# Forward pass of a hybrid model with attention, retention and recurrent blocks

A Trainium2 kernel in Tile, and a series of changes to it. Each change is traced through the code, then its result is given.

The kernel runs two `attn` and `ffn` layers, then an `even` and an `odd` block, on 512 tokens of width 1024. Activations lie in SBUF with features on partitions and time along the free dimension; most dense products split both operands into a high and a low F32R part and accumulate three matmuls per block in PSUM. Inside `attn`, an RWKV branch, a retention branch (`ret_qk`, `ret_gv`, `ret_head`, `ret_post`) and an MLA branch are written as Python generators, and their outputs gather in `mix` for the output projection. Tiles take slots by tag from pools opened for the whole kernel or for one phase, and the framework derives all semaphores from the reads and writes of each tile.

## The inputs

The reference program's inputs, by name, type and shape:

~~~text
x: float32 [1, 512, 1024]
positions: int32 [1, 512]
attn_norm: float32 [2, 1024]
w_in: float32 [2, 1024, 2592]
w_out: float32 [2, 1024, 1024]
rw_mu: float32 [2, 896]
rw_w0: float32 [2, 256]
rw_w2: float32 [2, 32, 256]
rw_a0: float32 [2, 256]
rw_a2: float32 [2, 32, 256]
rw_g2: float32 [2, 64, 256]
rw_k_k: float32 [2, 256]
rw_k_a: float32 [2, 256]
rw_r_k: float32 [2, 4, 64]
rw_gn_w: float32 [2, 256]
rw_gn_b: float32 [2, 256]
rw_v0: float32 [1, 256]
rw_v1: float32 [1, 256, 32]
rw_v2: float32 [1, 32, 256]
mla_q_norm: float32 [2, 384]
mla_kv_norm: float32 [2, 256]
mla_w_q_up: float32 [2, 384, 768]
mla_w_kv_up: float32 [2, 256, 1024]
ffn_norm: float32 [2, 1024]
w_gate_up: float32 [2, 1024, 5632]
w_down: float32 [2, 2816, 1024]
final_norm: float32 [1024]
even_norm_pre_2: float32 [1, 1024]
even_norm_post_2: float32 [1, 1024]
even_w_in_2: float32 [1, 1024, 6144]
rg_conv_w_2: float32 [1, 4, 1024]
rg_conv_b_2: float32 [1, 1024]
rg_gate_w_2: float32 [1, 2, 2, 8, 128, 128]
rg_gate_b_2: float32 [1, 2, 2, 8, 128]
rg_lambda_2: float32 [1, 2, 1024]
sc_conv_w_2: float32 [1, 3, 1024]
even_w_out_2: float32 [1, 2048, 1024]
odd_norm_pre_2: float32 [1, 1024]
odd_norm_post_2: float32 [1, 1024]
odd_w_in_2: float32 [1, 1024, 3104]
gla_w_gate_lr_2: float32 [1, 2, 16, 512]
gla_b_gate_2: float32 [1, 2, 512]
gla_norm_g_2: float32 [1, 256]
odd_w_out_2: float32 [1, 1024, 1024]
~~~

## The kernel

This version passes the check below. Parts that the changes do not touch are left out, as marked.

~~~python
import math
import numpy as np
import concourse.bass as bass
from concourse import mybir
F32 = mybir.dt.float32
F32R = mybir.dt.float32r
BF16 = mybir.dt.bfloat16
I32 = mybir.dt.int32
AF = mybir.ActivationFunctionType
ALU = mybir.AluOpType
AX = mybir.AxisListType
PSUM = bass.MemoryType.PSUM
DRAM = bass.MemoryType.DRAM
P = 128
T = 512
D = 1024
NB = T // P
KD = D // P
L2 = 2
DFF = 2816
NF = DFF // P
CH = 64
NCH = T // CH
UNIT = 1024
EPS = 1e-6
TWO_PI = 2.0 * math.pi
PI2_HI = 6.28125
PI2_MID = float(np.float32(TWO_PI - PI2_HI))
PI2_LO = float(np.float32(TWO_PI - PI2_HI - PI2_MID))
MAGIC = 12582912.0
WPRI = 300
EPRI = 300
CPRI = 500
WEAVE = 1.8
VAT = (1, 4, 7, 11)
QAT = 8
VDELAY = 1
QAHEAD = 4
RPOST = 4
MSCB = ("pa", "pr", "pa", "pr")
MOB = "pd"
POSTB = "pr"
QSCALE = 96 ** -0.5
SPRI = 600
KEPT = {"X": 16, "H": 8, "N": 3}
VECS = []
for _l in range(L2):
    VECS += [(f"attn_norm{_l}", 8), (f"ffn_norm{_l}", 8), (f"mu{_l}", 7), (f"w0{_l}", 2),
             (f"a0{_l}", 2), (f"k_k{_l}", 2), (f"k_a{_l}", 2), (f"r_k{_l}", 2),
             (f"gn_w{_l}", 2), (f"gn_b{_l}", 2), (f"q_norm{_l}", 3), (f"kv_norm{_l}", 2)]
VECS += [("v0", 2), ("final_norm", 8), ("even_pre", 8), ("even_post", 8), ("conv_w", 32),
         ("conv_b", 8), ("gate_b", 32), ("lam", 16), ("sc_w", 24), ("odd_pre", 8),
         ("b_gate", 8), ("gla_norm", 2)]
VOFF, NV = {}, 0
for _n, _c in VECS:
    VOFF[_n] = NV
    NV += _c
CONS = [("ident", 128), ("oblk", 128), ("cen", 128), ("sel", 128), ("mg", 128),
        ("causal", 128), ("hind", 2), ("onesd", 1), ("one384", 1), ("one256", 1),
        ("hind64", 2), ("rop", 3), ("scan0", 512)]
COFF, NC_ = {}, 0
for _n, _c in CONS:
    COFF[_n] = NC_
    NC_ += _c
def _constants():
    c = np.zeros((P, NC_), np.float32)
    def put(name, a):
        a = np.asarray(a, np.float32).reshape(P, -1)
        c[:, COFF[name]:COFF[name] + a.shape[1]] = a
    i = np.arange(P)
    put("ident", np.eye(P))
    blk = (i[:, None] // 64 == i[None, :] // 64).astype(np.float32)
    put("oblk", blk)
    put("cen", np.eye(P) - blk / 64.0)
    sel = np.zeros((P, P))
    for m in range(P):
        sel[m % 32, m] = sel[32 + m % 32, m] = 96 ** 0.5
    put("sel", sel)
    j64 = i % 64
    strict = j64[:, None] < j64[None, :]
    incl = j64[:, None] <= j64[None, :]
    put("mg", np.where(i[None, :] < 64, strict, incl))
    put("causal", np.where(i[None, :] > i[:, None], -1e30, 0.0))
    odd = np.concatenate([i[:, None] <= i[None, :], i[:, None] >= i[None, :],
                          np.tile(np.arange(T) % P != 0, (P, 1))], 1).astype(np.float32)
    put("hind", i[:, None] // 64 == np.arange(2)[None, :])
    put("hind64", (i[:, None] // 64 == np.arange(2)[None, :]) / 64.0)
    put("onesd", np.full((P, 1), 1.0 / D))
    put("one384", np.full((P, 1), 1.0 / 384))
    put("one256", np.full((P, 1), 1.0 / 256))
    inv64 = 10000.0 ** (-np.arange(0, 64, 2, dtype=np.float32) / np.float32(64))
    inv32 = 10000.0 ** (-np.arange(0, 32, 2, dtype=np.float32) / np.float32(32))
    put("rop", np.stack([inv64[i % 32], inv32[i % 16], np.where(i % 32 < 16, math.pi / 2, 0.0)], 1))
    t = np.arange(T)
    put("scan0", np.tile((t % CH != 0), (P, 1)))
    gam = 1.0 - 2.0 ** (-5.0 - np.arange(4, dtype=np.float64))
    dif = t[None, :] - i[:, None]
    dec = np.stack([np.where(dif >= 0, g ** np.maximum(dif, 0), 0.0) * 0.125 for g in gam], 1)
    xi = np.zeros((2, 2, 32, 16, 32), np.float32)
    for half in range(2):
        for ii in range(16):
            xi[half, :, :, ii, 16 * half + ii] = 1.0
    return c, np.ascontiguousarray(dec.transpose(1, 0, 2).astype(np.float32)), xi.reshape(P, T), odd
def _fm(w):
    k, n = w.shape
    return np.ascontiguousarray(w.reshape(k // P, P, n // P, P).transpose(2, 1, 0, 3)).reshape(n // P, P, k)
def _layout(inp):
    a = {k: np.asarray(v) for k, v in inp.items()}
    out = {"xT": np.ascontiguousarray(a["x"][0].T), "pos": np.ascontiguousarray(a["positions"])}
    RW, RT = 896, 1024
    def cols(v):
        return np.ascontiguousarray(v.reshape(-1, P).T)
    vec = np.zeros((P, NV), np.float32)
    def put(name, v):
        v = cols(np.asarray(v).reshape(-1))
        vec[:, VOFF[name]:VOFF[name] + v.shape[1]] = v
    swap32 = np.concatenate([np.arange(16, 32), np.arange(16)])
    pk, q_up, kv_up, win, wout, wgu, wd = [], [], [], [], [], [], []
    for l in range(L2):
        for n, s in [("attn_norm", "attn_norm"), ("ffn_norm", "ffn_norm"), ("mu", "rw_mu"), ("w0", "rw_w0"),
                     ("a0", "rw_a0"), ("k_k", "rw_k_k"), ("k_a", "rw_k_a"), ("r_k", "rw_r_k"),
                     ("gn_w", "rw_gn_w"), ("gn_b", "rw_gn_b"), ("q_norm", "mla_q_norm"), ("kv_norm", "mla_kv_norm")]:
            put(f"{n}{l}", a[s][l])
        w = a["w_in"][l]
        c0 = RW + RT
# ... lines 126 to 128 left out
        u = _fm(np.concatenate(parts, 1))
        vv = w[:, RW + 512:RW + 768].reshape(2, 4, P, 256).transpose(0, 2, 1, 3).reshape(2, P, UNIT)
        win.append(np.concatenate([u, vv], 0))
        wo = a["w_out"][l]
        wo = np.concatenate([wo[256:512], wo[512:], wo[:256]], 0)
        wout.append(_fm(wo))
        gu = a["w_gate_up"][l].reshape(D, 2, NF, P).transpose(0, 2, 1, 3).reshape(D, 2 * DFF)
        wgu.append(_fm(gu))
        wd.append(_fm(a["w_down"][l]))
        pk.append(np.concatenate([a["rw_w2"][l], a["rw_a2"][l], a["rw_g2"][l]], 0))
        q = a["mla_w_q_up"][l].reshape(384, 8, 96)
        blocks = []
        for h in range(8):
            nope, rope = q[:, h, :64], q[:, h, 64:]
            order = [nope, rope, rope[:, swap32]] if h % 2 == 0 else [rope, rope[:, swap32], nope]
            blocks.append(np.concatenate(order, 1))
        qq = np.stack(blocks, 1).reshape(3, P, 8, P).transpose(2, 0, 1, 3).reshape(24, P, P)
        q_up.append(qq.reshape(8, 3, P, P).transpose(0, 2, 1, 3).reshape(8, P, 384))
        kv = a["mla_w_kv_up"][l].reshape(256, 8, 128)
        kn = kv[:, :, :64].reshape(2, P, 4, P).transpose(1, 2, 0, 3).reshape(P, UNIT)
        vn = kv[:, :, 64:].reshape(2, P, 512).transpose(1, 0, 2).reshape(P, UNIT)
        kv_up.append(np.stack([kn[:, :512], kn[:, 512:], vn[:, :512], vn[:, 512:]], 0))
    put("v0", a["rw_v0"][0])
    put("final_norm", a["final_norm"])
    put("even_pre", a["even_norm_pre_2"][0])
    put("even_post", a["even_norm_post_2"][0])
    put("conv_w", a["rg_conv_w_2"][0])
    put("conv_b", a["rg_conv_b_2"][0])
    put("gate_b", a["rg_gate_b_2"][0])
    put("lam", a["rg_lambda_2"][0])
    put("sc_w", a["sc_conv_w_2"][0])
    put("odd_pre", a["odd_norm_pre_2"][0])
    put("b_gate", a["gla_b_gate_2"][0])
    put("gla_norm", a["gla_norm_g_2"][0])
    out.update(vec=vec, win=np.stack(win), wout=np.stack(wout), wgu=np.stack(wgu), wd=np.stack(wd),
               pk=np.stack(pk), qup=np.stack(q_up), kvup=np.stack(kv_up))
    out["v1"] = np.ascontiguousarray(a["rw_v1"][0].reshape(2, P, 32).transpose(1, 0, 2))
    out["v2"] = np.ascontiguousarray(a["rw_v2"][0])
    ew = a["even_w_in_2"][0].reshape(D, 6, 8, P).transpose(0, 2, 1, 3).reshape(D, 6 * D)
    out["ewin"] = _fm(ew)
    gw = a["rg_gate_w_2"][0].reshape(4, 8, P, P).transpose(1, 2, 0, 3)
    out["egate"] = np.ascontiguousarray(gw).reshape(8, P, 512)
    eo = a["even_w_out_2"][0].reshape(2, 8, P, D).transpose(1, 0, 2, 3).reshape(2 * D, D)
    out["ewout"] = _fm(eo).reshape(8, P, 2, UNIT)
    ow = a["odd_w_in_2"][0]
    out["owqk"] = _fm(ow[:, :1024])
    out["owv"] = np.ascontiguousarray(ow[:, 1024:2048].reshape(4, 2, P, 2, 512).transpose(3, 0, 2, 1, 4)).reshape(8, P, UNIT)
    out["owr"] = _fm(ow[:, 2048:3072])
    out["owlr"] = np.ascontiguousarray(ow[:, 3072:].reshape(8, P, 32).transpose(1, 0, 2)).reshape(P, 256)
# ... lines 178 to 185 left out
class _Kernel:
    def __init__(self, tc, a, pools, dump=None):
        self.tc, self.nc, self.a = tc, tc.nc, a
        self.cp, self.wp, self.tp, self.sp, self.psd, self.dr = pools
        self.php, self.phb = None, {}
        self.dbanks, self.turn = ["pd"], 0
        self.dump = dump or (lambda name, ap: None)
    def t(self, name, tag, dt=F32):
        if tag in KEPT:
            return self.tp.tile([P, T], dt, tag=tag, name=name, bufs=KEPT[tag])
        return self.php.tile([P, T], dt, tag=tag, name=name, bufs=self.phb[tag])
    def phase(self, name, **tags):
        k = self
        class Scope:
            def __enter__(self):
                self.pool = k.tc.tile_pool(name=name, bufs=1)
                k.php, k.phb = self.pool.__enter__(), tags
            def __exit__(self, *e):
                return self.pool.__exit__(*e)
        return Scope()
    def s(self, name, n, dt=F32):
        return self.sp.tile([P, n], dt, tag=f"{name}{n}", name=name)
    def s1(self, name, n, dt=F32):
        return self.sp.tile([P, n], dt, tag=f"{name}{n}", name=name, bufs=1)
    def bank(self, tag, name):
        return self.psd.tile([P, T], F32, tag=tag, name=name, bufs=2)
    def pd(self, name="pd"):
        self.turn += 1
        return self.bank(self.dbanks[self.turn % len(self.dbanks)], name)
    def pa(self, name="pa"):
        return self.bank("pa", name)
    def pt(self, name="pt"):
        return self.bank("pt", name)
    def pr(self, name="pr"):
        return self.bank("pr", name)
    def vc(self, name, i=0):
        o = VOFF[name] + i
        return self.vec[:, o:o + 1]
    def vch(self, name, i=0):
        o = VOFF[name] + i
        return self.vech[:, o:o + 1]
    def co(self, name, lo=0, hi=None):
        n = dict(CONS)[name]
        o = COFF[name]
        return self.cst[:, o + lo:o + (n if hi is None else hi)]
    def tt(self, out, x, y, op, eng=None):
        (eng or self.nc.vector).tensor_tensor(out, x, y, op)
    def mul(self, out, x, y, eng=None):
        self.tt(out, x, y, ALU.mult, eng)
    def add(self, out, x, y, eng=None):
        self.tt(out, x, y, ALU.add, eng)
    def sub(self, out, x, y, eng=None):
        self.tt(out, x, y, ALU.subtract, eng)
    def ts(self, out, x, s1, s2=None, op0=ALU.mult, op1=ALU.add, eng=None):
        if s2 is None:
            (eng or self.nc.vector).tensor_scalar(out=out, in0=x, scalar1=s1, scalar2=None, op0=op0)
        else:
            (eng or self.nc.vector).tensor_scalar(out=out, in0=x, scalar1=s1, scalar2=s2, op0=op0, op1=op1)
    def stt(self, out, x, s, y, op0=ALU.mult, op1=ALU.mult, eng=None):
        (eng or self.nc.vector).scalar_tensor_tensor(out=out, in0=x, scalar=s, in1=y, op0=op0, op1=op1)
    def act(self, out, x, f=AF.Copy, **kw):
        self.nc.scalar.activation(out, x, f, **kw)
    def split(self, x, name, tag, tag2=None):
        hi = self.t(name + "h", tag, F32R)
        lo = self.t(name + "l", tag2 or tag, F32R)
        self.act(hi, x)
        self.sub(lo, x, hi.bitcast(F32))
        return hi, lo
    def wunit(self, src, n=UNIT):
        nc = self.nc
        raw = self.wp.tile([P, UNIT], F32, tag="wr", name="wr", bufs=2)
        hi = self.wp.tile([P, UNIT], F32R, tag="wh", name="wh")
        lo = self.wp.tile([P, UNIT], F32R, tag="wl", name="wl")
# ... lines 259 to 263 left out
    def wsmall(self, src, tag, n=T):
        raw = self.wp.tile([P, UNIT], F32, tag="wr", name="wsr", bufs=2)
        hi, lo = self.t("wsh", tag, F32R), self.t("wsl", tag, F32R)
        self.nc.sync.dma_start(out=raw[:, :n], in_=src)
        self.act(hi[:, :n], raw[:, :n])
        self.sub(lo[:, :n], raw[:, :n], hi[:, :n].bitcast(F32))
        return hi, lo
    def evac(self, out, ps, y):
        with self.tc.high_priority(EPRI):
            self.mul(out, ps, y)
    def mm(self, out, lhsT, rhs, start, stop):
        self.nc.tensor.matmul(out=out, lhsT=lhsT, rhs=rhs, start=start, stop=stop)
    def mm3(self, out, a, b, first, last):
        self.mm(out, a[0], b[0], first, False)
        self.mm(out, a[0], b[1], False, False)
        self.mm(out, a[1], b[0], False, last)
    def dense(self, ps, w, xs, koff=0, first=True, last=True):
        n = len(xs)
        for k in range(n):
            c = slice((koff + k) * P, (koff + k + 1) * P)
            self.mm3(ps, (w[0][:, c], w[1][:, c]), xs[k], first and k == 0, last and k == n - 1)
    def dense_fm(self, src, xs):
        ps = self.pd()
        w = self.first.pop(0) if self.first else self.wunit(src)
        self.dense(ps, w, xs)
        return ps
    def rsqrt(self, x, n, key, bias=0.0, floor=None):
        with self.tc.high_priority(CPRI):
            return self.rsqrt_(x, n, key, bias, floor)
# ... lines 293 to 310 left out
    def col_sums(self, ps, c0, sq, rhs, first=True, last=True):
        n = rhs.shape[-1]
        for tb in range(NB):
            self.mm(ps[:, c0 + tb * n:c0 + (tb + 1) * n], sq[:, tb * P:(tb + 1) * P], rhs, first, last)
    def spread(self, r, ps, tag, heads=1):
        rep = self.t("rep", tag)
        with self.tc.high_priority(CPRI):
            self.nc.vector.tensor_copy(
                rep[:].rearrange("p (a b) -> p a b", b=P // heads),
                r.unsqueeze(2).to_broadcast([P, NB * heads, P // heads]))
        for tb in range(NB):
            self.nc.tensor.transpose(ps[:, tb * P:(tb + 1) * P], rep[:, tb * P:(tb + 1) * P], self.ident)
        return ps
    def accumulate(self, acc, x, first, eng=None, **kw):
        if first:
            self.act(acc, x, AF.Square, **kw)
        else:
            sq = self.t("sq", "N")
            self.act(sq, x, AF.Square, **kw)
            self.add(acc, acc, sq, eng)
    def setup(self):
        nc, a, cp = self.nc, self.a, self.cp
        self.cst = cp.tile([P, NC_], F32, name="cst")
        self.vec = cp.tile([P, NV], F32, name="vec")
        self.h = [self.t("h", "H") for _ in range(KD)]
        self.first = []
        with self.tc.high_priority(1000):
            nc.scalar.dma_start(out=self.vec, in_=a["vec"])
            self.pi = cp.tile([P, P], I32, name="posi")
            nc.scalar.dma_start(out=self.pi, in_=a["pos"].rearrange("a (q t) -> (a q) t", t=P).unsqueeze(1).to_broadcast([NB, 32, P]))
            for k in range(KD):
                nc.sync.dma_start(out=self.h[k], in_=a["xT"][k * P:(k + 1) * P, :])
                if k in (0, 2):
                    self.first.append(self.wunit(a["win"][0, 6 - 2 * k]))
            nc.sync.dma_start(out=self.cst, in_=a["cst"])
        self.ident = self.co("ident")
        self.vech = cp.tile([P, NV], F32, name="vech")
        self.ts(self.vech, self.vec, 0.5)
        self.omu = cp.tile([P, 14], F32, name="omu")
        for l in range(L2):
            self.ts(self.omu[:, 7 * l:7 * l + 7], self.vec[:, VOFF[f"mu{l}"]:VOFF[f"mu{l}"] + 7], -1.0, 1.0)
        self.gfe = cp.tile([P, 8], F32, name="gfe")
        self.mul(self.gfe, self.vec[:, VOFF["final_norm"]:VOFF["final_norm"] + 8],
                 self.vec[:, VOFF["even_pre"]:VOFF["even_pre"] + 8])
        self.idb = cp.tile([P, P], BF16, name="idb")
        self.mskb = cp.tile([P, P], BF16, name="mskb")
    def softplus(self):
# ... lines 358 to 377 left out
        self.c4 = cp.tile([P, 16], F32, name="c4")
        self.stt(self.c4, q, 2.0, m, ALU.mult, ALU.add)
        self.ts(self.c4, self.c4, 4.0)
    def rope_angles(self):
# ... lines 382 to 408 left out
        self.rope = self.dr.tile([P, 5, P], F32, tag="rope", name="rope")
# ... lines 410 to 416 left out
        def rows(x, o, n):
            return x[o:o + n].rearrange("p (q t) -> p q t", t=P)
# ... lines 419 to 426 left out
    def prenorm(self, gname, half=False, hasty=False, before=None):
# ... lines 428 to 447 left out
        rT = self.sp.tile([P, NB], F32, tag="rT", name="rT")
        self.nc.vector.tensor_copy(rT, r)
        pb = self.spread(r, self.pa("spread"), "N")
        RB = self.sp.tile([P, T], F32, tag="RB", name="RB", bufs=1)
        self.act(RB, pb)
        RH = None
        if half:
            RH = self.php.tile([P, T], F32, tag="RH", name="RH", bufs=1)
            self.act(RH, pb, AF.Copy, scale=0.5)
        return xs, rT, RB, RH
    def head_rstd(self, sqs, ind, name, bank, tag, bias=0.0, floor=None):
        ps = bank(name)
        n = len(sqs)
        for p, sq in enumerate(sqs):
            self.col_sums(ps, p * 2 * NB, sq, ind)
        r = self.rsqrt(ps[:, :2 * NB * n], 2 * NB * n, name, bias, floor)
        yield
        for p in range(n):
            pb = self.spread(r[:, p * 2 * NB:(p + 1) * 2 * NB], bank("spread"), tag, 2)
            yield pb
    def c64(self, x, half):
        return x[:, half * 256:(half + 1) * 256].rearrange("p (c t) -> p c t", t=CH)
# ... lines 470 to 472 left out
        def proj(m):
            ps = self.dense_fm(self.a["win"][l, m], xs)
            raw = self.t("raw", "R")
            self.evac(raw, ps, RB)
            q = self.t("shift", "R")
            self.act(q, raw, AF.Copy, scale=self.omu[:, 7 * l + m:7 * l + m + 1])
            self.stt(q[:, 1:], raw[:, :T - 1], self.vc(f"mu{l}", m), q[:, 1:], ALU.mult, ALU.add)
            pj[m] = q
# ... lines 481 to 562 left out
    def rwkv_values(self, l, st):
        nc = self.nc
        vs = st["v"]
        if l == 0:
            self.vfirst = self.dr.tile([2, P, T], F32, tag="vf", name="vf")
# ... lines 568 to 591 left out
    def rwkv_scores(self, l, st):
        nc = self.nc
        s1 = self.dr.tile([2, 32, 32, 32], F32, tag="s1", name="s1")
# ... lines 595 to 654 left out
    def rwkv_inverse(self, l, st, eng):
        nc = self.nc
        asub = self.php.tile([P, 32, 32], F32, tag="asub", name="asub", bufs=1)
# ... lines 658 to 671 left out
        tt = self.php.tile([P, 32, CH], F32, tag="tt", name="tt", bufs=1)
        nc.gpsimd.memset(tt[32:64, :, 0:32], 0.0)
        s2 = self.dr.tile([P, 16, 32], F32, tag="s2", name="s2")
# ... lines 675 to 681 left out
        for g in range(4):
            n21 = self.php.tile([P, 256], F32, tag="q1k", name="n21", bufs=3)
            n3 = n21[:, :256].rearrange("p (c t) -> p c t", t=32)
            t11 = self.php.tile([P, 256], F32, tag="q1k", name="t11", bufs=3)
# ... lines 686 to 692 left out
            w = self.php.tile([P, 256], F32, tag="q1k", name="mrgw", bufs=3)
# ... lines 694 to 699 left out
    def rwkv_chunk(self, l, st, c):
# ... lines 701 to 704 left out
        UV, TT = st["uv"][c], st["tt"][c // 2]
        G = [[st["g"][c // 2][e][:, 2 * (c % 2) + p] for p in range(2)] for e in range(2)]
        M = st["m"]
        b = self.php.tile([P, 256], F32, tag="q1k", name="bsb", bufs=3)
        for e in range(2):
            sl = slice(64 * e, 64 * e + 64)
            ps = self.pr("bch")
            for p in range(2):
# ... lines 713 to 715 left out
                if M is not None:
                    self.mm(o, st["ar"][p][c // 4][sl, c % 4, 0], M[sl, p, :], False, True)
            nc.vector.tensor_copy(b[0:64, e * P:e * P + P], ps[0:64, :P])
        ps = self.pr("uch")
        for h in range(4):
            p, e = divmod(h, 2)
            self.mm(ps[0:64, h * 64:h * 64 + 64], TT[0:64, 4 * e + 2 * (c % 2) + p], b[0:64, e * P + p * 64:e * P + p * 64 + 64], True, True)
        nc.vector.tensor_copy(UV[0:64], ps[0:64, :256])
        if c < NCH - 1:
            ps = self.pr("mch")
# ... lines 726 to 729 left out
            Mn = self.sp.tile([P, 2, 64], F32, tag="mst", name="mst")
            for p in range(2):
                gm = st["gam"][p][:, c:c + 1]
                if M is None:
                    self.ts(Mn[:, p], ps[:, p * 64:p * 64 + 64], gm)
                else:
                    mg = self.sp.tile([P, 64], F32, tag=f"mg{p}", name="mg")
# ... lines 737 to 740 left out
        for h in range(4):
            p, e = divmod(h, 2)
            sl = slice(64 * e, 64 * e + 64)
            o = ps[sl, p * 64:p * 64 + 64]
            self.mm(o, UV[:, h * 64:h * 64 + 64], G[e][p][:, 64:128], True, M is None)
            if M is not None:
                self.mm(o, M[sl, p, :], st["ar"][p][c // 4][sl, c % 4, 1], False, True)
        for p in range(2):
            self.act(st["y"][p][:, c * CH:c * CH + CH], ps[:, p * 64:p * 64 + 64])
    def rwkv_post(self, l, st, mix):
        ycs, sqs = [], []
        for p in range(2):
            ps = self.pr("yc")
            self.mm(ps, self.co("cen"), st["y"][p], True, True)
            yc, sq = self.t("yc", "R"), self.t("ycsq", "R")
            self.act(yc, ps)
# ... lines 757 to 759 left out
            yield
        rstd = self.head_rstd(sqs, self.co("hind64"), "gnss", self.pr, "R", bias=64e-5)
        next(rstd)
        yield
        for p, pb in enumerate(rstd):
            self.mul(ycs[p], ycs[p], pb)
            yield
# ... lines 767 to 772 left out
            self.dump(f"ya{l}{p}", bo)
            mix.append(self.split(bo, "mx", "R"))
            yield
    def ret_qk(self, l, xs, RB, st):
        st.update(q=[], k=[], g=[], v=[])
        for m in range(4):
            ps = self.dense_fm(self.a["win"][l, 13 + m], xs)
            x = self.t("rx", "H")
            self.evac(x, ps, RB)
            yield
            sw = self.t("rsw", "M")
            for q in range(4):
                self.act(sw[32 * (q ^ 1):32 * (q ^ 1) + 32], x[32 * q:32 * q + 32])
            self.mul(x, x, self.rc)
            self.mul(sw, sw, self.rs)
            self.add(x, x, sw)
            st["q" if m < 2 else "k"].append(x)
    def ret_gv(self, l, xs, rT, RB, st):
        for m in range(2):
            ps = self.dense_fm(self.a["win"][l, 17 + m], xs)
            x, th = self.t("rg", "M"), self.t("rth", "M")
            self.evac(x, ps, RB)
            self.act(th, x, AF.Tanh, scale=0.5)
            self.stt(x, th, 1.0, x, ALU.add, ALU.mult)
            st["g"].append(x)
            yield
        w = [self.wunit(self.a["win"][l, 19 + i]) for i in range(2)]
        vt = [self.t("rv", "M") for _ in range(2)]
        for tb in range(NB):
            ps = self.pd()
            for k in range(KD):
                c = slice((k % 4) * 256, (k % 4) * 256 + 256)
                b = slice(tb * P, tb * P + P)
                ww = w[k // 4]
                self.mm3(ps[:, :256], (xs[k][0][:, b], xs[k][1][:, b]), (ww[0][:, c], ww[1][:, c]), k == 0, k == KD - 1)
            v = vt[tb // 2][:, (tb % 2) * 256:(tb % 2) * 256 + 256]
            self.act(v, ps[:, :256], AF.Copy, scale=rT[:, tb:tb + 1])
            st["v"].append(v)
            if tb % 2:
                yield
    def ret_head(self, l, st, h):
        p, e = divmod(h, 2)
        sl = slice(64 * e, 64 * e + 64)
        if e == 0:
            st["y"], st["sq"] = st.get("y", []) + [self.t("ry", "M")], st.get("sq", []) + [self.t("rsq", "M")]
        out = None
        decay = self.t("decay", "I")
        self.nc.sync.dma_start(out=decay, in_=self.a["decay"][h])
        for jb in range(NB):
            n = T - jb * P
            ps = self.pa("rsc")
            self.mm(ps[:, :n], st["k"][p][sl, jb * P:jb * P + P], st["q"][p][sl, jb * P:], True, True)
            s = self.t("rs", "X")
            self.mul(s[:, :n], ps[:, :n], decay[:, :n])
            if out is None:
                out = self.pt("ro")
            self.mm(out[:, jb * P:], st["v"][jb][:, p * P:p * P + P], s[:, :n], jb == 0, jb == NB - 1)
            yield
        self.act(st["y"][p][sl], out[sl])
        self.act(st["sq"][p][sl], out[sl], AF.Square)
    def ret_post(self, l, st, mix):
        rstd = self.head_rstd(st["sq"], self.co("hind64"), "rss", self.pt, "N", bias=EPS)
        next(rstd)
        yield
        for p, pb in enumerate(rstd):
            y = st["y"][p]
            self.mul(y, y, pb)
            self.stt(y, y, 0.5, st["g"][p])
            self.dump(f"yb{l}{p}", y)
            mix.append(self.split(y, "mx", "M"))
    def mla_proj(self, l, xs, RB):
        zs, accs = [], []
        for m in range(6):
            ps = self.dense_fm(self.a["win"][l, 7 + m], xs)
            z = self.t("mz", "M")
            self.evac(z, ps, RB)
            zs.append(z)
            yield
            if m in (0, 3):
                accs.append(self.t("macc", "N"))
            if m < 5:
                self.accumulate(accs[-1], z, m in (0, 3))
        ps = self.pt("mss")
        self.col_sums(ps, 0, accs[0], self.co("one384"))
        self.col_sums(ps, NB, accs[1], self.co("one256"))
        r = self.rsqrt(ps[:, :2 * NB], 2 * NB, "mla", EPS)
        st = {"q": [], "kv": []}
        pq = self.spread(r[:, :NB], self.pt("spread"), "N")
        for m in range(3):
            self.stt(zs[m], zs[m], self.vc(f"q_norm{l}", m), pq)
            st["q"].append(zs[m])
        pk = self.spread(r[:, NB:], self.pt("spread"), "N")
        for m in range(2):
            self.stt(zs[3 + m], zs[3 + m], self.vc(f"kv_norm{l}", m), pk)
            st["kv"].append(zs[3 + m])
        kr = self.t("krt", "M")
        self.mul(kr[0:64], zs[5][0:64], self.tq[1][0:64])
        ps = self.pt("kr")
        self.mm(ps, self.co("sel")[0:64], kr[0:64], True, True)
        kk = self.t("kr", "M")
        self.act(kk, ps)
        st["kr"] = kk
        return st
    def mla_latents(self, l, st):
        st["q"] = [self.split(z, "ql", "X") for z in st["q"]]
        st["kv"] = [self.split(z, "kvl", "X") for z in st["kv"]]
        st["wv"] = [self.wsmall(self.a["kvup"][l, 2 + k], "R") for k in range(2)]
        st["v"] = []
    def mla_v(self, l, st, tb):
        ps = self.pd()
        b = slice(tb * P, tb * P + P)
        for k in range(2):
            self.mm3(ps, (st["kv"][k][0][:, b], st["kv"][k][1][:, b]), st["wv"][k], k == 0, k == 1)
        v = self.t("mv", "H")
        with self.tc.high_priority(EPRI):
            self.act(v, ps)
        st["v"].append(v)
    def mla_keys(self, l, st, i):
# ... lines 891 to 895 left out
        for e in range(2):
            k = self.t("mk", "R")
            a, b = slice(64 * e, 64 * e + 64), slice(64 - 64 * e, 128 - 64 * e)
            with self.tc.high_priority(EPRI):
                self.act(k[a], ps[a])
            self.nc.gpsimd.tensor_copy(k[b], st["kr"][b])
# ... lines 902 to 913 left out
    def mla_scores(self, qk, qb):
# ... lines 915 to 917 left out
        ps = self.bank(MSCB[qb], "msc")
        self.mm(ps[:, :n], q[:, qb * P:n], k[:, :n], True, False)
        self.mm(ps[:, qb * P:n], self.idb, self.mskb, False, True)
        nm = self.s("mmax", 1)
        nc.vector.tensor_reduce(out=nm, in_=ps[:, :n], axis=AX.X, op=ALU.max, negate=True)
        pr = self.t("mp", "R")
        sm = self.s("msum", 1)
        self.act(pr[:, :n], ps[:, :n], AF.Exp, bias=nm, accum_out=sm)
        nc.vector.reciprocal(sm, sm)
        self.ts(pr[:, :n], pr[:, :n], sm)
        return pr
    def mla_values(self, l, st, h, prs, mix):
        nc = self.nc
        i, e = divmod(h, 2)
        sl = slice(64 * e, 64 * e + 64)
        if e == 0:
            mix.append((self.t("mxh", "M", F32R), self.t("mxl", "M", F32R)))
        pair = mix[-1]
        out, last = None, None
        for kb in range(NB + 1):
            if kb < NB:
                ps = self.pt("mpt")
                for qb in range(kb, NB):
                    nc.tensor.transpose(ps[:, qb * P:qb * P + P], prs[qb][:, kb * P:kb * P + P], self.ident)
                pt = self.t("mpt", "R")
                c = slice(kb * P, T)
                self.act(pt[:, c], ps[:, c])
            if last is not None:
                c0, p0 = last
                if out is None:
                    out = self.bank(MOB, "mo")
                self.mm(out[:, c0], st["v"][kb - 1][:, i * P:i * P + P], p0[:, c0], kb == 1, kb == NB)
            if kb < NB:
                last = (c, pt)
                yield
        mh, ml = pair
        self.act(mh[sl], out[sl])
        self.sub(ml[sl], out[sl], mh[sl].bitcast(F32))
        if e == 1:
            self.dump(f"yc{l}{i}", mh.bitcast(F32))
    def attn(self, l):
        nc = self.nc
        self.dbanks = ["pd"]
        self.pk = self.php.tile([P, 256], F32, tag="pk", name="pk", bufs=1)
        nc.sync.dma_start(out=self.pk, in_=self.a["pk"][l])
        if l > 0:
            self.v1 = self.php.tile([P, 2, 32], F32, tag="v1", name="v1", bufs=1)
            nc.sync.dma_start(out=self.v1, in_=self.a["v1"])
            self.v2 = self.php.tile([32, 256], F32, tag="v2", name="v2", bufs=1)
            nc.sync.dma_start(out=self.v2, in_=self.a["v2"])
        self.dbanks = ["pd", "pt"]
        xs, rT, RB, _ = self.prenorm(f"attn_norm{l}", hasty=l == 0)
        if l == 0:
            self.act(self.idb, self.ident)
            self.act(self.mskb, self.co("causal"))
            self.rope_angles()
        self.rope_tables()
        st = self.rwkv_front(l, xs, RB)
        self.dbanks = ["pd"]
        ya, mix = [], []
        def side():
            yield from self.rwkv_scores(l, st)
            yield from self.rwkv_inverse(l, st, self.nc.vector)
            for c in range(NCH):
                self.rwkv_chunk(l, st, c)
                yield
        def main():
            rst = {}
            yield from self.ret_qk(l, xs, RB, rst)
            mst = yield from self.mla_proj(l, xs, RB)
            yield from self.ret_gv(l, xs, rT, RB, rst)
            self.mla_latents(l, mst)
            heads = (x for h in range(4) for x in self.ret_head(l, rst, h))
            qk = None
            for i, _ in enumerate(heads):
                if i in VAT:
                    self.mla_v(l, mst, VAT.index(i))
                if i == QAT:
                    qk = self.mla_queries(l, mst, 0)
                if i % 4 == 3:
                    yield
            rpost = self.ret_post(l, rst, mix)
            next(rpost)
            yield
            for _ in rpost:
                pass
            keys = {0: qk}
            probs, vals, post = {}, [], iter(())
# ... lines 1006 to 1026 left out
        mix = mix + ya
        self.dbanks = ["pd", "pt", "pa", "pr"]
        src = self.a["xT"] if l == 0 else self.h_kept
        self.h = [self.t("h", "H") for _ in range(KD)]
        for m in range(KD):
            self.nc.sync.dma_start(out=self.h[m], in_=src[m * P:(m + 1) * P, :])
        for m in range(KD):
            ps = self.dense_fm(self.a["wout"][l, m], mix)
            self.add(self.h[m], ps, self.h[m])
            self.dump(f"hA{l}{m}", self.h[m])
    def ffn(self, l):
        self.dbanks = ["pd", "pt", "pr"]
        xs, rT, RB, RH = self.prenorm(f"ffn_norm{l}", half=True)
        for k0 in range(0, NF, 8):
            n = min(8, NF - k0)
            acts = []
            for m in range(k0, k0 + n):
                pg = self.dense_fm(self.a["wgu"][l, 2 * m], xs)
                z = self.t("fz", "Z")
                self.evac(z, pg, RB)
                th = self.t("fth", "Z")
                self.act(th, z, AF.Tanh, scale=0.5)
                self.stt(z, th, 1.0, z, ALU.add, ALU.mult)
                pu = self.dense_fm(self.a["wgu"][l, 2 * m + 1], xs)
                self.evac(th, pu, RH)
                self.mul(z, z, th)
                acts.append(self.split(z, "fa", "F"))
            for m in range(KD):
                ps = self.pd()
                self.dense(ps, self.wunit(self.a["wd"][l, m, :, k0 * P:(k0 + n) * P], n * P), acts)
                self.add(self.h[m], ps, self.h[m])
        if l == 0:
            self.h_kept = self.dr.tile([D, T], F32, tag="hk", name="hk")
        for m in range(KD):
            self.dump(f"hF{l}{m}", self.h[m])
            if l == 0:
                self.nc.sync.dma_start(out=self.h_kept[m * P:(m + 1) * P, :], in_=self.h[m])
    def even(self):
# ... lines 1065 to 1081 left out
        r = self.sp.tile([P, 2 * NB], F32, tag="r12", name="r12")
# ... lines 1083 to 1089 left out
        RB = self.sp.tile([P, T], F32, tag="RB", name="RB", bufs=1)
        self.act(RB, pb)
        pb = self.spread(r[:, :NB], self.pa("spread"), "N")
        RF = self.php.tile([P, T], F32, tag="RH", name="RH", bufs=1)
        self.act(RF, pb)
        mix = []
        def silu2(ps):
            z, th = self.t("ez", "D"), self.t("eth", "D")
            self.evac(z, ps, RB)
            self.act(th, z, AF.Tanh, scale=0.5)
            self.stt(z, th, 1.0, z, ALU.add, ALU.mult)
            return z
# ... lines 1102 to 1176 left out
        def post(m):
            self.stt(ys[m], ys[m], self.vc("even_post", m), pb)
            self.add(self.h[m], self.h[m], ys[m])
            self.dump(f"x3{m}", self.h[m])
        self.even_post = post
    def odd(self):
# ... lines 1183 to 1185 left out
        oc = self.php.tile([P, 768], F32, tag="oc", name="oc", bufs=1)
        nc.sync.dma_start(out=oc, in_=a["ocst"])
        mf, mb, scanp = oc[:, 0:P], oc[:, P:2 * P], oc[:, 2 * P:]
        raw = self.wp.tile([P, UNIT], F32, tag="wr", name="wr", bufs=2)
        nc.sync.dma_start(out=raw[:, :256], in_=a["owlr"])
        whi = self.wp.tile([P, UNIT], F32R, tag="wh", name="wh")
        wlo = self.wp.tile([P, UNIT], F32R, tag="wl", name="wl")
# ... lines 1193 to 1243 left out
        def gates():
            for i in range(KD):
                ps = self.dense_fm(a["owr"][i], xs)
                z, th = self.t("orz", "G"), self.t("orth", "S")
                self.evac(z, ps, RB)
                self.act(th, z, AF.Tanh, scale=0.5)
                self.stt(z, th, 1.0, z, ALU.add, ALU.mult)
                rg.append(z)
                yield
        def val(tb, h):
            return vts[tb][h // 2][:, (h % 2) * 256:(h % 2) * 256 + 256]
        qs, ks, kts, gam = {}, {}, {}, {}
        def decays():
            for h in range(4):
                for d in range(2):
# ... lines 1259 to 1269 left out
                    g = self.sp.tile([P, NB], F32, tag=f"ogam{d}{h}", name="ogam")
# ... lines 1271 to 1294 left out
        def bc(m, r, c):
            return m[r, c].unsqueeze(1).to_broadcast([r.stop - r.start, 4, 64])
# ... lines 1297 to 1361 left out
        def recurrence():
            for n in range(NB):
                scores(n)
                yield
            for hp in range(2):
                for d in range(2):
                    yield from states(hp, d)
            for h in range(4):
                yield from output(h)
        weave(values(), decays(), 1, self.tc)
        self.dbanks = ["pd", "pt"]
        weave(gates(), recurrence(), 2.4, self.tc)
        x3 = []
        for tb in range(NB):
            halves = []
            for n in range(2):
                ps = self.pa("ox3")
                for k in range(4):
                    nc.tensor.transpose(ps[:, k * P:k * P + P], self.h[4 * n + k][:, tb * P:tb * P + P], self.ident)
                x = self.t("ox3", "V")
                self.act(x, ps)
# ... lines 1383 to 1385 left out
        for n in range(2):
            nc.sync.dma_start(out=post[n], in_=a["opost"][:, n * T:n * T + T].to_broadcast([P, T]))
        self.dbanks = ["pd", "pt", "pr", "pa"]
        ws = []
        for g in ((0, 1), (2,), (3,)):
            pss = {(tb, n): self.pd() for tb in g for n in range(2)}
            for k, ns in [(k, (n,)) for n in range(2) for k in range(KD)] if g == (3,) else [(k, (0, 1)) for k in range(KD)]:
                if len(ws) <= k:
                    ws.append(self.wout(a["owout"][k], k))
                for tb in g:
                    b = slice(tb * P, tb * P + P)
                    for n in ns:
                        self.mm3(pss[tb, n], (mix[k][0][:, b], mix[k][1][:, b]), ws[k][n], k == 0, k == KD - 1)
            for tb in g:
                self.odd_out(tb, [pss[tb, 0], pss[tb, 1]], post, x3)
    def wout(self, src, k):
# ... lines 1402 to 1404 left out
        raw = self.wp.tile([P, UNIT], F32, tag="wr", name="wr", bufs=2)
        self.nc.sync.dma_start(out=raw, in_=src)
        out = []
        for n in range(2):
            c = slice(n * T, n * T + T)
            hi, lo = (self.t("wo", tag, F32R) for tag in (("L", "QS") if k < 7 else ("G", "G")))
            self.act(hi, raw[:, c])
            self.sub(lo, raw[:, c], hi.bitcast(F32))
            out.append((hi, lo))
        return out
    def odd_out(self, tb, pss, post, x3):
            nc, a = self.nc, self.a
            b = slice(tb * P, tb * P + P)
            ss = self.s("oss", 2)
            ys = []
            for n in range(2):
                junk, y = self.t("ojunk", "S"), self.t("oy", "K")
                self.act(junk, pss[n], AF.Square, accum_out=ss[:, n:n + 1])
                self.mul(y, pss[n], post[n])
                ys.append(y)
            s1 = self.s("oss1", 1)
            self.add(s1, ss[:, 0:1], ss[:, 1:2])
            self.ts(s1, s1, 1.0 / D)
            r = self.rsqrt(s1, 1, "o2", EPS)
            for n in range(2):
                y = ys[n]
                self.stt(y, y, r, x3[tb][n], ALU.mult, ALU.add)
                nc.sync.dma_start(out=a["out"][b, n * 512:n * 512 + 512], in_=y)
    def run(self):
        self.setup()
        for l in range(L2):
            with self.phase("attn", R=26, M=16, I=2):
                self.attn(l)
            with self.phase("ffn", F=40, Z=8):
                self.ffn(l)
        self.softplus()
        with self.phase("even", A=16, B=16, D=7, U=3, G=6, W=2):
            self.even()
        with self.phase("odd", Q=8, V=8, G=8, L=8, QS=8, K=8, S=3):
            self.odd()
def weave(main, side, rate, tc, pri=0):
    credit, done = 0.0, False
    for _ in main:
        credit += rate
        while credit >= 1.0 and not done:
            credit -= 1.0
            with tc.high_priority(pri):
                done = next(side, "end") == "end"
    if not done:
        for _ in side:
            pass
def _pools(tc):
    return (tc.tile_pool(name="cst", bufs=1), tc.tile_pool(name="wts", bufs=3), tc.tile_pool(name="tmp", bufs=1),
            tc.tile_pool(name="sml", bufs=2), tc.tile_pool(name="ps", bufs=1, space=PSUM),
            tc.tile_pool(name="dram", bufs=1, space=DRAM))
def _build(tc, a, dump=None, stop=None):
    from contextlib import ExitStack
    with ExitStack() as es:
        pools = [es.enter_context(p) for p in _pools(tc)]
        k = _Kernel(tc, a, pools, dump)
        if stop is None:
            k.run()
        else:
            stop(k)
def kernel(**inputs):
    import concourse.bacc as bacc
    from concourse.bass_utils import run_bass_kernel_spmd
    from concourse.tile import TileContext
    nc = bacc.Bacc("TRN2", target_bir_lowering=False, num_devices=1)
    arrays, aps = _layout(inputs), {}
    for name, v in arrays.items():
        aps[name] = nc.dram_tensor(name, v.shape, mybir.dt.from_np(v.dtype), kind="ExternalInput").ap()
    aps["out"] = nc.dram_tensor("out", (T, D), F32, kind="ExternalOutput").ap()
    with TileContext(nc) as tc:
        _build(tc, aps)
    r = run_bass_kernel_spmd(nc, [arrays], core_ids=[0])
    return r.results[0]["out"].reshape(1, T, D)
~~~

## The check

Each version is built for the chip and then run in the instruction-level simulator with its race detector on. The run must end, and the outputs must be finite and agree with the reference within bounds. A version can fail by a data race (a PSUM bank conflict among them), a semaphore race, a deadlock, NaN or inf, wrong values, a read of memory that it has not written, or a refusal by the build. The simulator fills memory that was never written with NaN and refuses most reads of bytes that still belong to an earlier tile. Tile gives a tile its slot at its first write; tiles of one tag take their slots in the order in which the code first writes them, while other ready work may be reordered; a deadlock over slots is found when the kernel is built.

## Change 1, to the kernel above

~~~diff
--- before.py
+++ after.py
@@ -56,7 +56,7 @@
     VOFF[_n] = NV
     NV += _c
 CONS = [("ident", 128), ("oblk", 128), ("cen", 128), ("sel", 128), ("mg", 128),
-        ("causal", 128), ("hind", 2), ("onesd", 1), ("one384", 1), ("one256", 1),
+        ("causal", 128), ("upper", 128), ("hind", 2), ("onesd", 1), ("one384", 1), ("one256", 1),
         ("hind64", 2), ("rop", 3), ("scan0", 512)]
 COFF, NC_ = {}, 0
 for _n, _c in CONS:
@@ -80,6 +80,7 @@
     strict = j64[:, None] < j64[None, :]
     incl = j64[:, None] <= j64[None, :]
     put("mg", np.where(i[None, :] < 64, strict, incl))
+    put("upper", i[:, None] <= i[None, :])
     put("causal", np.where(i[None, :] > i[:, None], -1e30, 0.0))
     odd = np.concatenate([i[:, None] <= i[None, :], i[:, None] >= i[None, :],
                           np.tile(np.arange(T) % P != 0, (P, 1))], 1).astype(np.float32)
@@ -94,13 +95,15 @@
     t = np.arange(T)
     put("scan0", np.tile((t % CH != 0), (P, 1)))
     gam = 1.0 - 2.0 ** (-5.0 - np.arange(4, dtype=np.float64))
-    dif = t[None, :] - i[:, None]
-    dec = np.stack([np.where(dif >= 0, g ** np.maximum(dif, 0), 0.0) * 0.125 for g in gam], 1)
+    dec = np.zeros((4, P, T))
+    for m in range(4):
+        g = gam[2 * (m % 2) + i // 64][:, None]
+        dec[m] = g ** (t - T // 2)[None, :] if m < 2 else 0.125 * g ** (T // 2 - t)[None, :]
     xi = np.zeros((2, 2, 32, 16, 32), np.float32)
     for half in range(2):
         for ii in range(16):
             xi[half, :, :, ii, 16 * half + ii] = 1.0
-    return c, np.ascontiguousarray(dec.transpose(1, 0, 2).astype(np.float32)), xi.reshape(P, T), odd
+    return c, dec.astype(np.float32), xi.reshape(P, T), odd
 def _fm(w):
     k, n = w.shape
     return np.ascontiguousarray(w.reshape(k // P, P, n // P, P).transpose(2, 1, 0, 3)).reshape(n // P, P, k)
@@ -785,7 +788,10 @@
                 self.act(sw[32 * (q ^ 1):32 * (q ^ 1) + 32], x[32 * q:32 * q + 32])
             self.mul(x, x, self.rc)
             self.mul(sw, sw, self.rs)
+            dec = self.t("rdec", "M")
+            self.nc.sync.dma_start(out=dec, in_=self.a["decay"][m])
             self.add(x, x, sw)
+            self.mul(x, x, dec)
             st["q" if m < 2 else "k"].append(x)
     def ret_gv(self, l, xs, rT, RB, st):
         for m in range(2):
@@ -810,26 +816,48 @@
             st["v"].append(v)
             if tb % 2:
                 yield
+    def ret_states(self, l, st):
+        st["R"] = []
+        for p in range(2):
+            ps, kt = self.pt("rkt"), self.t("rkt", "X")
+            for j in range(NB - 1):
+                self.nc.tensor.transpose(ps[:, j * P:j * P + P], st["k"][p][:, j * P:j * P + P], self.ident)
+            self.act(kt[:, :384], ps[:, :384])
+            ps = self.pa("rkv")
+            R = self.php.tile([P, 192], F32, tag=f"ret_r{p}", name="ret_r", bufs=1)
+            for j in range(NB - 1):
+                b = slice(j * P, j * P + P)
+                self.mm(ps[:, b], kt[:, b], st["v"][j][:, p * P:p * P + P], True, True)
+                for e in range(2):
+                    sl, c = slice(64 * e, 64 * e + 64), slice(64 * j, 64 * j + 64)
+                    new = ps[sl, j * P + 64 * e:j * P + 64 * e + 64]
+                    if j == 0:
+                        self.nc.vector.tensor_copy(R[sl, c], new)
+                    else:
+                        self.add(R[sl, c], new, R[sl, 64 * j - 64:64 * j])
+            st["R"].append(R)
     def ret_head(self, l, st, h):
         p, e = divmod(h, 2)
         sl = slice(64 * e, 64 * e + 64)
         if e == 0:
             st["y"], st["sq"] = st.get("y", []) + [self.t("ry", "M")], st.get("sq", []) + [self.t("rsq", "M")]
-        out = None
-        decay = self.t("decay", "I")
-        self.nc.sync.dma_start(out=decay, in_=self.a["decay"][h])
-        for jb in range(NB):
-            n = T - jb * P
-            ps = self.pa("rsc")
-            self.mm(ps[:, :n], st["k"][p][sl, jb * P:jb * P + P], st["q"][p][sl, jb * P:], True, True)
-            s = self.t("rs", "X")
-            self.mul(s[:, :n], ps[:, :n], decay[:, :n])
-            if out is None:
-                out = self.pt("ro")
-            self.mm(out[:, jb * P:], st["v"][jb][:, p * P:p * P + P], s[:, :n], jb == 0, jb == NB - 1)
-            yield
+        ps, out, s = self.pa("rsc"), self.pt("ro"), self.t("rs", "X")
+        k, q = st["k"][p], st["q"][p]
+        blocks = [slice(j * P, j * P + P) for j in range(NB)]
+        for b in blocks:
+            self.mm(ps[:, b], k[sl, b], q[sl, b], True, True)
+        yield
+        self.mul(s[:].rearrange("p (n t) -> p n t", t=P), ps[:].rearrange("p (n t) -> p n t", t=P),
+                 self.co("upper").unsqueeze(1).to_broadcast([P, NB, P]))
+        yield
+        for j, b in enumerate(blocks):
+            if j:
+                self.mm(out[sl, b], st["R"][p][sl, 64 * j - 64:64 * j], q[sl, b], True, False)
+            self.mm(out[sl, b], st["v"][j][:, h * 64:h * 64 + 64], s[:, b], j == 0, True)
+        yield
         self.act(st["y"][p][sl], out[sl])
         self.act(st["sq"][p][sl], out[sl], AF.Square)
+        yield
     def ret_post(self, l, st, mix):
         rstd = self.head_rstd(st["sq"], self.co("hind64"), "rss", self.pt, "N", bias=EPS)
         next(rstd)
@@ -987,6 +1015,7 @@
             mst = yield from self.mla_proj(l, xs, RB)
             yield from self.ret_gv(l, xs, rT, RB, rst)
             self.mla_latents(l, mst)
+            self.ret_states(l, rst)
             heads = (x for h in range(4) for x in self.ret_head(l, rst, h))
             qk = None
             for i, _ in enumerate(heads):
@@ -1433,7 +1462,7 @@
     def run(self):
         self.setup()
         for l in range(L2):
-            with self.phase("attn", R=26, M=16, I=2):
+            with self.phase("attn", R=26, M=15, I=2):
                 self.attn(l)
             with self.phase("ffn", F=40, Z=8):
                 self.ffn(l)
~~~

Retention is rewritten: decay tables scale q and k in `ret_qk`, `ret_states` builds prefix states `R`, `ret_head` masks only diagonal blocks with `upper`, and `M` drops to 15. Two things are to be checked: whether the scaled q and k, `upper` and `R` together give the reference's causal decayed sum, and whether 15 slots of `M` serve all its tiles with `rdec` added.

Row i of tile m belongs to head `2 * (m % 2) + i // 64`. The table gives q the factor g^(t-256) and k the factor 0.125·g^(256-j), whose product is 0.125·g^(t-j). `upper` keeps key i <= query t in a diagonal block. `ret_states` adds the kᵀv products of blocks 0 to 2 in turn, so `R[sl, 64 * j - 64:64 * j]` sums blocks 0 to j-1, and all 192 columns are written.

For j > 0 the `R` matmul starts `out[sl, b]` and the masked one adds; block 0 has the masked one alone. The Trainium skill's page "PSUM — Partial Sum Buffer" states that a starting matmul clears written-bits over the bank in the quadrants it writes, not data, so finished blocks survive later starts. Each earlier key counts once. `ret_head` yields four times, so sixteen steps still reach `VAT` and `QAT`.

One trip of `ret_qk` holds one `rsw` and one `rdec`. Of the printed `M` tiles, the second `rv` makes ten (five `mz`, `kr`, two `rg`, two `rv`), `ret_head` nine. Four `mx`, eight `mxh`/`mxl` and `kr` make thirteen, the largest printed set, within 15, and each reused slot was last read by code written earlier.

Verdict: it passes the check.

Result: the version passed the check.

## Change 2, on top of change 1

~~~diff
--- before.py
+++ after.py
@@ -80,7 +80,6 @@
     strict = j64[:, None] < j64[None, :]
     incl = j64[:, None] <= j64[None, :]
     put("mg", np.where(i[None, :] < 64, strict, incl))
-    put("upper", i[:, None] <= i[None, :])
     put("causal", np.where(i[None, :] > i[:, None], -1e30, 0.0))
     odd = np.concatenate([i[:, None] <= i[None, :], i[:, None] >= i[None, :],
                           np.tile(np.arange(T) % P != 0, (P, 1))], 1).astype(np.float32)
~~~

The line in `_constants` that fills the `upper` columns is removed, while the `CONS` entry and the read in `ret_head` stay. Two things are to be checked: whether every other constant still lies at the offset that `COFF` gives it, and whether the `upper` columns of `cst` hold the causal mask that `ret_head` multiplies into `s`.

`COFF` and `NC_` are computed by a loop over `CONS`, and the entry `("upper", 128)` is still there. `put` writes each constant at `COFF[name]`, and `co` reads at the same `COFF[name]`. Removing one `put` call moves no offset, so `ident`, `causal`, `hind` and the rest stay where their readers look.

`c` begins as `np.zeros((P, NC_), np.float32)`, and the removed line was the one that filled the 128 `upper` columns. They stay 0. The load of `cst` in `setup` still writes those columns, so the read is of written, finite bytes.

`ret_head` multiplies the four diagonal score blocks in `ps` by `self.co("upper")`, so `s` is 0 in all 512 columns. The matmul with `st["v"][j]` then contributes 0 to every block. Tokens 0 to 127 have no `R` term, so their retention output is exactly 0. Tokens 128 to 511 see only the keys of earlier blocks and lose every key of their own, including the token itself, whose undecayed weight is the largest. The values are finite and wrong.

Verdict: it gives wrong values.

Result: the version gave wrong values.

~~~text
output 0 (1, 512, 1024): relative error 7.389e-01 (under 2e-2 is asked for); farthest at (0, 473, 224): 3.056644916534424 for -3.4036061763763428
~~~

## Change 3, to the kernel above

This one passes the check and is taken as given; a later change starts from it.

~~~diff
--- before.py
+++ after.py
@@ -810,6 +810,26 @@
             st["v"].append(v)
             if tb % 2:
                 yield
+    def ret_states(self, l, st):
+        st["R"] = []
+        for p in range(2):
+            ps, kt = self.pt("rkt"), self.t("rkt", "X")
+            for j in range(NB - 1):
+                self.nc.tensor.transpose(ps[:, j * P:j * P + P], st["k"][p][:, j * P:j * P + P], self.ident)
+            self.act(kt[:, :384], ps[:, :384])
+            ps = self.pa("rkv")
+            R = self.php.tile([P, 192], F32, tag=f"ret_r{p}", name="ret_r", bufs=1)
+            for j in range(NB - 1):
+                b = slice(j * P, j * P + P)
+                self.mm(ps[:, b], kt[:, b], st["v"][j][:, p * P:p * P + P], True, True)
+                for e in range(2):
+                    sl, c = slice(64 * e, 64 * e + 64), slice(64 * j, 64 * j + 64)
+                    new = ps[sl, j * P + 64 * e:j * P + 64 * e + 64]
+                    if j == 0:
+                        self.nc.vector.tensor_copy(R[sl, c], new)
+                    else:
+                        self.add(R[sl, c], new, R[sl, 64 * j - 64:64 * j])
+            st["R"].append(R)
     def ret_head(self, l, st, h):
         p, e = divmod(h, 2)
         sl = slice(64 * e, 64 * e + 64)
~~~

## Change 4, on top of change 3

~~~diff
--- before.py
+++ after.py
@@ -56,7 +56,7 @@
     VOFF[_n] = NV
     NV += _c
 CONS = [("ident", 128), ("oblk", 128), ("cen", 128), ("sel", 128), ("mg", 128),
-        ("causal", 128), ("hind", 2), ("onesd", 1), ("one384", 1), ("one256", 1),
+        ("causal", 128), ("upper", 128), ("hind", 2), ("onesd", 1), ("one384", 1), ("one256", 1),
         ("hind64", 2), ("rop", 3), ("scan0", 512)]
 COFF, NC_ = {}, 0
 for _n, _c in CONS:
@@ -80,6 +80,7 @@
     strict = j64[:, None] < j64[None, :]
     incl = j64[:, None] <= j64[None, :]
     put("mg", np.where(i[None, :] < 64, strict, incl))
+    put("upper", i[:, None] <= i[None, :])
     put("causal", np.where(i[None, :] > i[:, None], -1e30, 0.0))
     odd = np.concatenate([i[:, None] <= i[None, :], i[:, None] >= i[None, :],
                           np.tile(np.arange(T) % P != 0, (P, 1))], 1).astype(np.float32)
@@ -94,13 +95,15 @@
     t = np.arange(T)
     put("scan0", np.tile((t % CH != 0), (P, 1)))
     gam = 1.0 - 2.0 ** (-5.0 - np.arange(4, dtype=np.float64))
-    dif = t[None, :] - i[:, None]
-    dec = np.stack([np.where(dif >= 0, g ** np.maximum(dif, 0), 0.0) * 0.125 for g in gam], 1)
+    dec = np.zeros((4, P, T))
+    for m in range(4):
+        g = gam[2 * (m % 2) + i // 64][:, None]
+        dec[m] = g ** (t - T // 2)[None, :] if m < 2 else 0.125 * g ** (T // 2 - t)[None, :]
     xi = np.zeros((2, 2, 32, 16, 32), np.float32)
     for half in range(2):
         for ii in range(16):
             xi[half, :, :, ii, 16 * half + ii] = 1.0
-    return c, np.ascontiguousarray(dec.transpose(1, 0, 2).astype(np.float32)), xi.reshape(P, T), odd
+    return c, dec.astype(np.float32), xi.reshape(P, T), odd
 def _fm(w):
     k, n = w.shape
     return np.ascontiguousarray(w.reshape(k // P, P, n // P, P).transpose(2, 1, 0, 3)).reshape(n // P, P, k)
@@ -785,7 +788,10 @@
                 self.act(sw[32 * (q ^ 1):32 * (q ^ 1) + 32], x[32 * q:32 * q + 32])
             self.mul(x, x, self.rc)
             self.mul(sw, sw, self.rs)
+            dec = self.t("rdec", "M")
+            self.nc.sync.dma_start(out=dec, in_=self.a["decay"][m])
             self.add(x, x, sw)
+            self.mul(x, x, dec)
             st["q" if m < 2 else "k"].append(x)
     def ret_gv(self, l, xs, rT, RB, st):
         for m in range(2):
@@ -1007,6 +1013,7 @@
             mst = yield from self.mla_proj(l, xs, RB)
             yield from self.ret_gv(l, xs, rT, RB, rst)
             self.mla_latents(l, mst)
+            self.ret_states(l, rst)
             heads = (x for h in range(4) for x in self.ret_head(l, rst, h))
             qk = None
             for i, _ in enumerate(heads):
@@ -1453,7 +1460,7 @@
     def run(self):
         self.setup()
         for l in range(L2):
-            with self.phase("attn", R=26, M=16, I=2):
+            with self.phase("attn", R=26, M=15, I=2):
                 self.attn(l)
             with self.phase("ffn", F=40, Z=8):
                 self.ffn(l)
~~~

The decay tables take a new form and scale q and k in `ret_qk`, `upper` is added, `attn` calls `ret_states`, and `M` drops to 15; `ret_head` keeps its text. Two things are to be checked: whether 15 slots of `M` suffice with `rdec` among their tiles, and whether `a["decay"][h]`, as `ret_head` multiplies it into `s`, gives the reference's masked weights.

In one trip of `ret_qk`, `rsw` ends at `self.add(x, x, sw)` and `rdec` at `self.mul(x, x, dec)`, so two of the printed `M` tiles are held. Of the printed tiles, the second `rv` makes ten with five `mz`, `kr` and two `rg`. The largest printed set is four `mx`, eight `mxh`/`mxl` and `kr`, thirteen. Fifteen slots suffice.

The new `dec[m]` holds g^(t-256) for m < 2 and 0.125·g^(256-t) otherwise, positive at every row and column. With these, q and k already carry 0.125·g^(t-j) into the scores. `ret_head` still loads `self.a["decay"][h]` and forms `s` by multiplying with `decay[:, :n]`, its only factor on the scores. Nothing there is 0 for key > query, `upper` is not read in `ret_head`, and the states in `R` are not used by it either.

Take head 0, query 10, key 100, both in block 0. The reference weight is 0. Here it is 0.125·0.96875^(-90) times `decay[100, 10]`, which is 0.984375^(-246): about 105. Future keys dominate early tokens, and past keys are scaled twice. The output is wrong.

Verdict: it gives wrong values.

Result: the version gave wrong values.

~~~text
output 0 (1, 512, 1024): relative error 7.532e-01 (under 2e-2 is asked for); farthest at (0, 13, 530): 3.927083969116211 for -3.454218626022339
~~~

## Change 5, to the kernel above

~~~diff
--- before.py
+++ after.py
@@ -1433,7 +1433,7 @@
     def run(self):
         self.setup()
         for l in range(L2):
-            with self.phase("attn", R=26, M=16, I=2):
+            with self.phase("attn", R=26, M=15, I=2):
                 self.attn(l)
             with self.phase("ffn", F=40, Z=8):
                 self.ffn(l)
~~~

The `attn` phase now gives tag `M` 15 slots where it had 16. Two things are to be checked: whether no point from `ret_qk` through `ret_gv` and `ret_head` needs more than 15 `M` tiles held at once, and whether the `mx`, `mxh` and `mxl` tiles of `ret_post` and `mla_values` get slots whose release does not depend on later work.

In `ret_qk` each `rsw` is last read by `self.add(x, x, sw)`, so one is held per trip. Of the printed `M` tiles, `mla_proj` holds six `mz` and `krt`, seven; the sixth `mz` and `krt` end before `kr` is written. In `ret_gv` five `mz`, `kr`, two `rg` and two `rv` make ten of the printed tiles, and an `rth` ends before the first `rv`. `mla_latents` reads the five `mz` for the last time. Of the printed tiles, `ret_head` then holds `kr`, two `rg`, two `rv`, two `ry` and two `rsq`, nine. None of these points passes 15.

In `ret_post` the four `mx` tiles join `kr`, two `rg` and two `ry`, nine of the printed tiles, since `col_sums` has read both `rsq`. Each `rg` ends at its `self.stt` and each `ry` at its own split. `mla_values` appends one `mxh`/`mxl` pair for each two of eight heads, eight tiles. With four `mx` and `kr` that is thirteen. Every slot these tiles take over was last read by code written earlier, so no wait points forward. All twelve are read by the `wout` products, and the next layer opens a new pool. The 15 slots serve every printed tile in turn.

Verdict: it passes the check.

Result: the version passed the check.

## Change 6, on top of change 1

~~~diff
--- before.py
+++ after.py
@@ -788,10 +788,7 @@
                 self.act(sw[32 * (q ^ 1):32 * (q ^ 1) + 32], x[32 * q:32 * q + 32])
             self.mul(x, x, self.rc)
             self.mul(sw, sw, self.rs)
-            dec = self.t("rdec", "M")
-            self.nc.sync.dma_start(out=dec, in_=self.a["decay"][m])
             self.add(x, x, sw)
-            self.mul(x, x, dec)
             st["q" if m < 2 else "k"].append(x)
     def ret_gv(self, l, xs, rT, RB, st):
         for m in range(2):
~~~

In `ret_qk`, the `rdec` tile, its load from `a["decay"][m]` and the multiply by it are removed; the rest of the retention code stays. Two things are to be checked: whether the remaining tiles of tag `M` still get their slots in first-write order, and whether the q and k that `ret_states` and `ret_head` read carry the per-head decay of the reference.

With `rdec` gone, `rsw` is the only `M` tile of a `ret_qk` trip, and `self.add(x, x, sw)` ends it. The others follow in first-write order: `mz`, `krt`, `kr`, `rg` with `rth`, `rv`, `ry` with `rsq`, `mx`, then `mxh`/`mxl`. The largest printed set is four `mx`, eight `mxh`/`mxl` and `kr`, thirteen of 15 slots, and each reused slot was last read by earlier code.

In the version it starts from, the multiply by `dec` put g^(t-256) on q and 0.125·g^(256-j) on k, so their product carried 0.125·g^(t-j). Now `x` goes into `st` after the rotation alone. `ret_head` multiplies diagonal scores by `upper`, whose entries are 0 or 1. `ret_states` adds block products with no factor between them.

Each past key therefore has weight 1 at any distance. For head 0, with g = 0.96875, a key 400 tokens back should weigh about 3e-6 of the current one and now weighs the same. The normalisation in `ret_post` scales a whole head per token and cannot restore relative weights among keys, so the output values are wrong.

Verdict: it gives wrong values.

Result: the version gave wrong values.

~~~text
output 0 (1, 512, 1024): relative error 5.277e-01 (under 2e-2 is asked for); farthest at (0, 470, 461): -5.663117408752441 for 0.193094402551651
~~~
